# A change to a kernel

A Trainium2 kernel in Tile for eight cores. Each change is traced through the code before it is run; then its result is given, and at the end why.

## The inputs

From the reference program:

~~~python
D_MODEL = 1024
BATCH = 1
SEQ = 1024
DEPTH = 2
MEM_LEN = 256
BRANCH_WIDTH = D_MODEL // 2
N_BRANCH = 3
DA_QK_DIM = 64
DA_V_DIM = 2 * DA_QK_DIM
DA_WIDTH = BRANCH_WIDTH
DA_HEADS = DA_WIDTH // DA_V_DIM
DA_QK_WIDTH = 2 * DA_HEADS * DA_QK_DIM
RW_HEAD = 64
RW_WIDTH = BRANCH_WIDTH
RW_HEADS = RW_WIDTH // RW_HEAD
RW_DECAY_LORA = 64
RW_AAA_LORA = 64
RW_SHIFT_WIDTH = 3 * RW_WIDTH + RW_DECAY_LORA + RW_AAA_LORA
MU_SPLITS = (RW_WIDTH, 2 * RW_WIDTH, 3 * RW_WIDTH, 3 * RW_WIDTH + RW_DECAY_LORA)
CA_HEADS = 4
CA_WIDTH = BRANCH_WIDTH
CA_HEAD_DIM = CA_WIDTH // CA_HEADS
ROPE_THETA = 500000.0
ROPE_FRAC = 4
Q_BLOCK = 128
NORM_EPS = 1e-6
GN_EPS = 64e-5
IN_SIZES = (
    DA_QK_WIDTH, DA_QK_WIDTH, DA_WIDTH, DA_WIDTH,
    RW_WIDTH, RW_WIDTH, RW_WIDTH, RW_DECAY_LORA, RW_AAA_LORA,
    RW_WIDTH,
    CA_WIDTH, CA_WIDTH,
    N_BRANCH * D_MODEL,
)
IN_WIDTH = sum(IN_SIZES)
IN_SPLITS = tuple(sum(IN_SIZES[:i + 1]) for i in range(len(IN_SIZES) - 1))
def setup_float32(seed: int = 0) -> dict:
    key = jax.random.key(0)
    ks = jax.random.split(key, 24)
    L = DEPTH
    n = lambda k, shape, s: s * jax.random.normal(k, shape, jnp.float32)
    return {
        'x': n(ks[0], (BATCH, SEQ, D_MODEL), 1.0),
        'mem': n(ks[1], (BATCH, MEM_LEN, D_MODEL), 1.0),
        'norm_g': 1.0 + n(ks[2], (L, D_MODEL), 0.05),
        'mem_norm_g': 1.0 + n(ks[3], (L, D_MODEL), 0.05),
        'w_in': n(ks[4], (L, D_MODEL, IN_WIDTH), D_MODEL ** -0.5),
        'w_mem_kv': n(ks[5], (L, D_MODEL, 2 * CA_WIDTH), D_MODEL ** -0.5),
        'da_q_norm': 1.0 + n(ks[6], (L, DA_QK_DIM), 0.05),
        'da_k_norm': 1.0 + n(ks[7], (L, DA_QK_DIM), 0.05),
        'da_lambda': n(ks[8], (L, 4, DA_QK_DIM), 0.1),
        'da_subln': 1.0 + n(ks[9], (L, DA_V_DIM), 0.05),
        'rw_mu': jax.random.uniform(ks[10], (L, RW_SHIFT_WIDTH), jnp.float32),
        'rw_w0': -3.0 + n(ks[11], (L, RW_WIDTH), 1.0),
        'rw_w_up': n(ks[12], (L, RW_DECAY_LORA, RW_WIDTH), 0.1),
        'rw_a0': n(ks[13], (L, RW_WIDTH), 0.1),
        'rw_a_up': n(ks[14], (L, RW_AAA_LORA, RW_WIDTH), RW_AAA_LORA ** -0.5),
        'rw_k_k': 0.85 + n(ks[15], (L, RW_WIDTH), 0.05),
        'rw_k_a': 1.0 + n(ks[16], (L, RW_WIDTH), 0.05),
        'rw_r_k': n(ks[17], (L, RW_HEADS, RW_HEAD), 0.1),
        'rw_ln_g': 1.0 + n(ks[18], (L, RW_WIDTH), 0.05),
        'rw_ln_b': n(ks[19], (L, RW_WIDTH), 0.02),
        'ca_q_norm': 1.0 + n(ks[20], (L, CA_HEAD_DIM), 0.05),
        'ca_k_norm': 1.0 + n(ks[21], (L, CA_HEAD_DIM), 0.05),
        'w_branch': n(ks[22], (L, N_BRANCH, BRANCH_WIDTH, D_MODEL), BRANCH_WIDTH ** -0.5),
        'w_out': n(ks[23], (L, D_MODEL, D_MODEL), D_MODEL ** -0.5),
    }
def setup_float32(seed=0):
    import zlib
    import numpy as np
    out = dict(_drawn_inputs(seed))
    spreads = {}
    factors = {'mem_norm_g': 8.0,
     'da_q_norm': 3.146,
     'da_k_norm': 3.028,
     'da_lambda': 3.619,
     'da_subln': 3.262,
     'rw_a0': 3.156,
     'rw_k_k': 3.698,
     'rw_ln_b': 6.058,
     'ca_q_norm': 8.0,
     'ca_k_norm': 8.0}
    for name, (base, spread) in spreads.items():
        noise = np.random.default_rng([zlib.crc32(name.encode()), seed]).standard_normal(out[name].shape)
        drawn = base * np.exp(spread * noise) if base else spread * noise
        out[name] = __import__('jax').numpy.asarray(drawn.astype(out[name].dtype))
    for name, factor in factors.items():
        out[name] = (out[name] * factor).astype(out[name].dtype)
    return out
def setup_inputs():
    return {k: jnp.asarray(v).astype(jnp.bfloat16) for k, v in setup_float32(0).items()}
~~~

## The kernel

This version passes the check below. Parts that the changes do not touch are left out, as marked.

~~~python
import contextlib
import math
import ml_dtypes
import numpy as np
from concourse import bass, mybir
BF = mybir.dt.bfloat16
F32 = mybir.dt.float32
I32 = mybir.dt.int32
F32R = mybir.dt.float32r
AF = mybir.ActivationFunctionType
OP = mybir.AluOpType
AX = mybir.AxisListType
PSUM = bass.MemoryType.PSUM
DBG = [None]
ALL = ("core_a", "core_b", "hbm")
GROUPS = [list(range(8))]
NT = 8
NCH = 5
C = 64
LDC = -0.5 * math.exp(-0.5)
EPS = 1e-6
GN_EPS = 64e-5
# ... lines 23 to 39 left out
    def put(name, a):
        nonlocal off
        a = np.asarray(a, np.float32)
        assert a.shape[0] == 128
        cols[name] = (off, a.shape[1])
        parts.append(a)
        off += a.shape[1]
# ... lines 47 to 50 left out
    same = (p // C) == (f // C)
# ... lines 52 to 78 left out
class Mixer:
    WINDOW, NEED = 3.4, 1.6
    def __init__(self):
        self.now = 0.0
        self.lanes = []
        self.wide = []
    def add(self, gen, at=0.0, bulk=False):
        ln = [gen, self.now + at, bulk]
        self.lanes.append(ln)
        return ln
    def _recent(self):
        self.wide = [w for w in self.wide if w[0] > self.now - self.WINDOW]
        return sum(w[1] for w in self.wide)
    def pump(self, until, only=None):
        while self.now < until:
            if only is not None and only not in self.lanes:
                return
            ready = [ln for ln in self.lanes if ln[1] <= self.now]
            if not ready:
                nxt = min((ln[1] for ln in self.lanes), default=until)
                self.now = min(until, nxt)
                continue
            bulk = [ln for ln in ready if ln[2]]
            rest = [ln for ln in ready if not ln[2]]
            ln = bulk[0] if bulk and (not rest or self._recent() < self.NEED) else rest[0]
            r = next(ln[0], None)
            if r is None:
                self.lanes.remove(ln)
                continue
            cost, sleep = r
            self.now += cost
            if ln[2]:
                self.wide.append((self.now, cost))
            ln[1] = self.now + sleep
    def main(self, gen):
        for cost, gap in gen:
            self.now += cost
            if cost > 1.7:
                self.wide.append((self.now, cost))
            self.pump(self.now + gap)
    def drain(self, ln):
        self.pump(1e9, only=ln)
def kernel(tc, ins, outs):
    nc = tc.nc
    V, S, G, T = nc.vector, nc.scalar, nc.gpsimd, nc.tensor
    dbg = DBG[0] or (lambda n, a: None)
    out = outs[0]
    cst_np, cols, rope_np = _constants()
    cst_d = nc.inline_tensor(cst_np, name="kcst")
    rope_d = nc.inline_tensor(rope_np, name="krope")
    pid = nc.sync.partition_id()
    pida = nc.scalar.partition_id()
    w_in = ins["w_in"]
    mix = Mixer()
    with contextlib.ExitStack() as es:
        one = es.enter_context(tc.sbuf_pool(name="one", bufs=1))
        par = es.enter_context(tc.sbuf_pool(name="par", bufs=2))
        wk = es.enter_context(tc.sbuf_pool(name="wk", bufs=1))
        wch = es.enter_context(tc.sbuf_pool(name="wchp", bufs=NCH))
        sm = es.enter_context(tc.sbuf_pool(name="sm", bufs=2))
        psp = es.enter_context(tc.tile_pool(name="psp", bufs=3, space=PSUM))
        psr = es.enter_context(tc.tile_pool(name="psr", bufs=2, space=PSUM))
        psd = es.enter_context(tc.tile_pool(name="psd", bufs=3, space=PSUM))
        ET = mybir.EngineType
        es.enter_context(tc.manual_schedule(engines={ET.PE, ET.Activation, ET.DVE, ET.SP}))
        def ps_p(dt=F32):
            return psp.tile([128, 512 if dt == F32 else 1024], dt, name="pp")
        def ps_r(dt=F32):
            return psr.tile([128, 512 if dt == F32 else 1024], dt, name="pr")
        def ps_d(dt=F32):
            return psd.tile([128, 512 if dt == F32 else 1024], dt, name="pd")
        ld = nc.sync.dma_start
        lda = nc.scalar.dma_start
        cst = one.tile([128, cst_np.shape[1]], BF, name="cst")
        rope = one.tile([128, 2, NT, 8], F32, name="rope")
        x0 = one.tile([128, 1024], BF, name="x0")
        ld(out=x0[:], in_=ins["x"][0])
        lda(out=cst[:], in_=cst_d[:, :])
        def cc(name):
            o, n = cols[name]
            return cst[:, o : o + n]
        ident = cc("ident")
        ident32 = one.tile([128, 128], F32, name="ident32")
        def bc8(ap2d, n=NT):
            return ap2d.unsqueeze(1).to_broadcast([ap2d.shape[0], n, ap2d.shape[1]])
        def bcl(ap2d, m):
            return ap2d.unsqueeze(2).to_broadcast([ap2d.shape[0], ap2d.shape[1], m])
        def fl(t):
            return t[:].rearrange("p a b -> p (a b)")
        def rsqrt(v, n, scale, eps, tag):
            h = sm.tile([128, n], F32, name="rs_h" + tag)
            y = sm.tile([128, n], F32, name="rs_y" + tag)
            t = sm.tile([128, n], F32, name="rs_t" + tag)
            if eps < 1e-20:
                V.tensor_scalar(h[:], v, -0.5 * scale, -0.5 * eps, OP.mult, OP.min)
            else:
                V.tensor_scalar(h[:], v, -0.5 * scale, -0.5 * eps, OP.mult, OP.add)
            V.tensor_single_scalar(y[:].bitcast(I32), h[:].bitcast(I32), 0x7FFFFFFF, OP.bitwise_and)
            V.tensor_scalar(y[:].bitcast(I32), y[:].bitcast(I32), -0.5, float(0x5F3759DF - (1 << 22)), OP.mult, OP.add)
            for _ in range(3):
                if n == 1:
                    V.tensor_scalar(t[:], y[:], y[:, 0:1], h[:, 0:1], OP.mult, OP.mult)
                else:
                    V.tensor_tensor(t[:], y[:], y[:], OP.mult)
                    V.tensor_tensor(t[:], t[:], h[:], OP.mult)
                V.scalar_tensor_tensor(y[:], t[:], 1.5, y[:], OP.add, OP.mult)
            return y
        def load_params(l, ld, pid):
            q = {}
            def b(name, ap, n):
                t = par.tile([128, n], BF, name="p_" + name)
                ld(out=t[:], in_=ap.partition_broadcast(128))
                q[name] = t
            mu = par.tile([128, 3], BF, name="p_mu")
            G.memset(mu[64:128, 2:3], 0.0)
            ld(out=mu[:, 0:1], in_=ins["rw_mu"][l, 1536:1664].unsqueeze(1))
            for i in range(3):
                src = ins["rw_mu"][l, bass.ds(pid * 64 + 512 * i, 64)].unsqueeze(1)
                ld(out=mu[64 * (i % 2) : 64 * (i % 2) + 64, 1 + i // 2 : 2 + i // 2], in_=src)
            q["mu"] = mu
            up = par.tile([128, 64], BF, name="p_up")
# ... lines 200 to 202 left out
            b0 = par.tile([128, 64], BF, name="p_b0")
# ... lines 204 to 211 left out
            qk = par.tile([128, 128], BF, name="p_qkg")
            ld(out=qk[:, 0:64], in_=ins["da_q_norm"][l].partition_broadcast(128))
            ld(out=qk[:, 64:128], in_=ins["da_k_norm"][l].partition_broadcast(128))
            q["qkg"] = qk
            b("sub", ins["da_subln"][l], 128)
            lam = par.tile([128, 4, 64], BF, name="p_lam")
# ... lines 218 to 220 left out
        def load_ng(l):
            t = par.tile([128, 1024], BF, name="p_ng")
            ld(out=t[:], in_=ins["norm_g"][l].partition_broadcast(128))
            return t
        def cs(dst, l, c0, n):
            ld(out=dst, in_=w_in[l, :, c0 if isinstance(c0, slice) else bass.ds(c0, n)].rearrange("(k p) c -> p k c", p=128))
        def load_rw_w(l):
            rw = one.tile([128, 8, 320], BF, name="w_rw")
            cs(rw[:, :, 0:128], l, slice(3584, 3712), 128)
            for i in range(3):
                cs(rw[:, :, 128 + i * 64 : 192 + i * 64], l, pid * 64 + (2048 + 512 * i), 64)
            return rw
        def load_da_w(l):
            da = one.tile([128, 8, 256], BF, name="w_da")
            cs(da[:, :, 0:64], l, pid * 64, 64)
            cs(da[:, :, 64:128], l, pid * 64 + 512, 64)
            cs(da[:, :, 128:256], l, (pid // 2) * 128 + 1024, 128)
            return da
        order = []
        for l in range(2):
            for n, o in (("zb", 3712), ("za", 1536), ("q", 4224), ("zc", 4736)):
                order.append(((l, n), w_in[l, :, o : o + 512], BF))
            for j in (4, 5, 0, 1, 2, 3):
                order.append(((l, "g", j), w_in[l, :, 5248 + 512 * j : 5760 + 512 * j], BF))
            for n in (2, 0, 1):
                if l == 0 and n == 2:
                    for i in range(2):
                        order.append(((l, "b", n, i), ins["w_branch"][l, n, 256 * i : 256 * i + 256], F32R))
                else:
                    order.append(((l, "b", n, 0), ins["w_branch"][l, n], BF))
            for i in range(2):
                if l == 0:
                    order.append(((l, "o", i), ins["w_out"][l, 512 + 256 * i : 768 + 256 * i], F32R))
                else:
                    order.append(((l, "o", i), ins["w_out"][l, 512 * i : 512 * i + 512], BF))
        keys = [o[0] for o in order]
        loaded = {}
        gate = [None]
        def prefetch(upto):
            while len(loaded) < min(upto, len(order)):
                key, src, dt = order[len(loaded)]
                t = wch.tile([128, 4096 if dt == BF else 2048], dt, name="wch")
                i = (ld if dt == BF else G.dma_start)(
                    out=t[:].rearrange("p (k c) -> p k c", k=src.shape[0] // 128), in_=src.rearrange("(k p) c -> p k c", p=128)
                )
                if gate[0] is not None:
                    tc.add_manual_dep(
                        i.ins, gate[0], mybir.DependencyInfo(mybir.DependencyClass.Sync, mybir.DependencyReason.DATA), reason="after the gather"
                    )
                    gate[0] = None
                loaded[key] = t
        hold = [0]
        def used(key):
            hold[0] = max(hold[0], keys.index(key) + 1 + NCH)
            prefetch(hold[0])
        def norm_and_send(x_ap, ng, l, parts=None):
            junk = wk.tile([128, 1024], BF, name="junk", tag="dsq")
            ssq = sm.tile([128, 2], F32, name="ssq")
            for j in range(2):
                js = slice(j * 512, j * 512 + 512)
                S.activation(junk[:, js], x_ap[:, js], AF.Square, accum_out=ssq[:, j : j + 1])
            s1 = sm.tile([128, 1], F32, name="ssq1")
            V.tensor_tensor(s1[:], ssq[:, 0:1], ssq[:, 1:2], OP.add)
            rn = rsqrt(s1[:], 1, 1.0 / 1024, EPS, "1")
            h = wk.tile([128, 1024], BF, name="h", tag="loT")
            hl = one.tile([128, 8, 128], BF, name="hl")
            for j in range(2):
                js = slice(j * 512, j * 512 + 512)
                V.scalar_tensor_tensor(h[:, js], x_ap[:, js], rn[:, 0:1], ng[:, js], OP.mult, OP.mult)
                pt = ps_p(BF)
                for k in range(4):
                    T.transpose(pt[:, k * 128 : k * 128 + 128], h[:, j * 512 + k * 128 : j * 512 + k * 128 + 128], ident)
                e = S.activation(hl[:, 4 * j : 4 * j + 4, :].rearrange("p a b -> p (a b)"), pt[:, 0:512], AF.Copy)
            hT = one.tile([128, 8, 1032], BF, name="hT")
            V.memset(hT[:, :, 7:8], 0.0)
            view = hT[:, :, 8:1032].rearrange("p k (r t) -> p k r t", r=8)
            with tc.collective(replica_groups=GROUPS, shared_outs=[view], sems=1) as co:
                (recv,) = co.sems
                co.remote_dma_broadcast_einops(view, hl[:], remote_sem=recv, repeat="R p k t -> S p k R t")
                co.wait_inc(recv, 16, acquire=[view])
            gate[0] = e.ins.name
            def low_part():
                h32 = wk.tile([128, 1024], F32, name="h32", tag="qk")
                hlo = wk.tile([128, 1024], BF, name="hlo", tag="rkT")
                for j in range(2):
                    js = slice(j * 512, j * 512 + 512)
                    V.scalar_tensor_tensor(h32[:, js], x_ap[:, js], rn[:, 0:1], ng[:, js], OP.mult, OP.mult)
                    V.tensor_tensor(hlo[:, js], h32[:, js], h[:, js], OP.subtract)
                yield
                ll = one.tile([128, 8, 128], BF, name="ll")
                pt = ps_p(BF)
                for k in range(8):
                    T.transpose(pt[:, k * 128 : k * 128 + 128], hlo[:, k * 128 : k * 128 + 128], ident)
                e = S.activation(fl(ll), pt[:], AF.Copy)
                lo = None
                if l == 0:
                    gate[0] = e.ins.name
                    lo = one.tile([128, 8, 1024], BF, name="lo", tag="allm")
                    lv = lo[:].rearrange("p k (r t) -> p k r t", r=8)
                    with tc.collective(replica_groups=GROUPS, shared_outs=[lv], sems=1) as co:
                        (recv,) = co.sems
                        co.remote_dma_broadcast_einops(lv, ll[:], remote_sem=recv, repeat="R p k t -> S p k R t")
                        co.wait_inc(recv, 16, acquire=[lv])
                yield ll, lo
            return hT, hl, low_part()
        mem = {}
        def mem_load(after):
            lg = (pid // 4)
            hd = (pid % 4)
            memt = wk.tile([128, 2, 1024], BF, name="memt", tag="xf")
            i = ld(out=memt[:], in_=ins["mem"][0].rearrange("(a p) d -> p a d", p=128))
            tc.add_manual_dep(i.ins, after, mybir.DependencyInfo(mybir.DependencyClass.Sync, mybir.DependencyReason.DATA), reason="after the gather")
            g = wk.tile([128, 1024], BF, name="memg", tag="yT")
            ld(out=g[:], in_=ins["mem_norm_g"][bass.ds(lg, 1)][0].partition_broadcast(128))
            wkv = wk.tile([128, 8, 256], BF, name="wkv", tag="brA")
            for j in range(2):
                ld(
                    out=wkv[:, :, j * 128 : j * 128 + 128],
                    in_=ins["w_mem_kv"][bass.ds(lg, 1), :, bass.ds(hd * 128 + 512 * j, 128)][0].rearrange("(k p) c -> p k c", p=128),
                )
            gq = wk.tile([128, 2, 128], BF, name="memgq")
            ld(out=gq[:, 0, :], in_=ins["ca_q_norm"][bass.ds(lg, 1)][0].partition_broadcast(128))
            ld(out=gq[:, 1, :], in_=ins["ca_k_norm"][bass.ds(lg, 1)][0].partition_broadcast(128))
            mem.update(memt=memt, g=g, wkv=wkv, gq=gq)
        def mem_lane():
            memt, g, wkv, gq = (mem[n] for n in ("memt", "g", "wkv", "gq"))
            ssq = sm.tile([128, 2], F32, name="mssq")
            mT = wk.tile([128, 8, 256], BF, name="mT", tag="brB")
            mL = wk.tile([128, 8, 256], BF, name="mL")
            junk = wk.tile([128, 1024], BF, name="junk", tag="yc")
            for a in range(2):
                S.activation(junk[:], memt[:, a, :], AF.Square, accum_out=ssq[:, a : a + 1])
            rn = rsqrt(ssq[:], 2, 1.0 / 1024, EPS, "2")
            yield 0, 4.0
            for a in range(2):
                h = wk.tile([128, 1024], BF, name="mh", tag="cP")
                hlo = wk.tile([128, 1024], BF, name="mhlo", tag="cPT")
                for j in range(2):
                    js = slice(j * 512, j * 512 + 512)
                    h32 = wk.tile([128, 512], F32, name="mh32", tag="cqT")
                    V.scalar_tensor_tensor(h32[:], memt[:, a, js], rn[:, a : a + 1], g[:, js], OP.mult, OP.mult)
                    S.activation(h[:, js], h32[:], AF.Copy)
                    V.tensor_tensor(hlo[:, js], h32[:], h[:, js], OP.subtract)
                yield 0, 4.0
                for src, dst in ((h, mT), (hlo, mL)):
                    pt = ps_p(BF)
                    for j in range(8):
                        T.transpose(pt[:, j * 128 : j * 128 + 128], src[:, j * 128 : j * 128 + 128], ident)
                    S.activation(dst[:, :, a * 128 : a * 128 + 128], pt[:].rearrange("p (a b) -> p a b", a=8), AF.Copy)
                    yield 0.55, 0.5
            yield 0, 1.0
            pk = ps_p()
            for a in range(2):
                for m, src in enumerate((mT, mL)):
                    for k in range(8):
                        T.matmul(pk[:, a * 256 : a * 256 + 256], src[:, k, a * 128 : a * 128 + 128], wkv[:, k, :], start=k == 0 and m == 0, stop=k == 7 and m == 1)
                    yield 0.9, 0
            kv = wk.tile([128, 2, 256], F32, name="kv", tag="cqT")
            S.activation(kv[:].rearrange("p a b -> p (a b)"), pk[:], AF.Copy)
            ks = sm.tile([128, 2], F32, name="mks")
            for a in range(2):
                S.activation(junk[:, 0:128], kv[:, a, 0:128], AF.Square, accum_out=ks[:, a : a + 1])
            rk = rsqrt(ks[:], 2, 1.0 / 128, EPS, "2")
            gg = wk.tile([128, 128], F32, name="gg")
            V.tensor_tensor(gg[:], gq[:, 0, :], gq[:, 1, :], OP.mult)
            kn = wk.tile([128, 2, 128], F32, name="kn", tag="cP")
            for a in range(2):
                V.scalar_tensor_tensor(kn[:, a, :], kv[:, a, 0:128], rk[:, a : a + 1], gg[:], OP.mult, OP.mult)
            snd = wk.tile([128, 512], F32R, name="memsnd", tag="yT")
            yield 0, 6.0
            pt = ps_p()
            for a in range(2):
                T.transpose(pt[:, a * 128 : a * 128 + 128], kn[:, a, :], ident32[:])
            V.tensor_copy(snd[:, 0:256], pt[:, 0:256])
            V.tensor_copy(snd[:, 256:512].rearrange("p (a b) -> p a b", a=2), kv[:, :, 128:256])
            while "dalo" not in flags:
                yield 0.01, 1.0
            allm = one.tile([128, 8, 512], F32R, name="allm")
            with tc.collective(replica_groups=GROUPS, shared_outs=[allm[:]], sems=1) as co:
                (recv,) = co.sems
                co.remote_dma_broadcast_einops(allm[:], snd[:], remote_sem=recv, repeat="R p f -> S p R f")
                co.wait_inc(recv, 16, acquire=[allm[:]])
            yield 0.3, 12.0
            flags["allm"] = allm
        flags = {}
        def rw_main(l, q, w, hT, res):
            f = fl
            mu32 = sm.tile([128, 3], F32, name="mu32")
            V.tensor_copy(mu32[:], q["mu"][:])
            om = sm.tile([128, 3], F32, name="om32")
            V.tensor_scalar(om[:], mu32[:], -1.0, 1.0, OP.mult, OP.add)
            tiles = {}
            def proj(g, M, hf):
                pw = ps_r()
                for k in range(8):
                    T.matmul(pw[0:M, :], w[:, k, g * 128 : g * 128 + M], hT[:, k, 8 + 512 * hf : 520 + 512 * hf], start=k == 0, stop=k == 7)
                if hf == 0:
                    pS = wk.tile([128, 1026], F32, name="pS%d" % g, tag="pS" + "aba"[g])
                    V.memset(pS[:, 0:1], 0.0)
                    dst = wk.tile([128, 1024], BF, name=("loT", "rkT", "vT")[g])
# ... lines 421 to 425 left out
            for hf in range(2):
                loT = proj(0, 128, hf)
                S.activation(loT[0:64, hf * 512 : hf * 512 + 512], loT[0:64, hf * 512 : hf * 512 + 512], AF.Tanh)
                yield 1.75, 0
            for hf in range(2):
                rkT = proj(1, 128, hf)
                yield 1.75, 0
            th = []
            for j in range(2):
                pw = ps_r()
                T.matmul(pw[:], cc("ones")[j * 64 : j * 64 + 1, :], bc8(q["b0"][j * 64 : j * 64 + 1, :]), start=True, stop=False, skip_group_check=True)
                for i in range(NT):
                    T.matmul(
                        pw[:, i * 64 : i * 64 + 64],
                        loT[j * 64 : j * 64 + 64, i * 128 : i * 128 + 128],
                        q["up"][j * 64 : j * 64 + 64, :],
                        start=False,
# ... lines 443 to 445 left out
                t = wk.tile([128, NT, 64], F32 if j == 0 else BF, name="th%d" % j)
                S.activation(f(t), pw[:], AF.Tanh, scale=0.5)
                th.append(t)
                if j == 0:
                    sg = wk.tile([128, NT, 64], BF, name="sg")
# ... lines 451 to 455 left out
            E = {}
# ... lines 457 to 460 left out
            rk = wk.tile([128, NT, 128], BF, name="rk")
            pt = ps_r(BF)
            for i in range(NT):
                T.transpose(pt[:, i * 128 : i * 128 + 128], rkT[:, i * 128 : i * 128 + 128], ident)
            V.tensor_copy(rk[:].rearrange("p a b -> p (a b)"), pt[:])
            r, k = rk[:, :, 0:64], rk[:, :, 64:128]
            for n, pp, sc in (("E1", pci, LDC), ("Ei", pci, -LDC), ("E0", pce, LDC)):
                E[n] = wk.tile([128, NT, 64], BF, name=n)
                S.activation(f(E[n]), pp[:], AF.Exp, scale=sc)
            yield 0.55, 0
            kk = wk.tile([128, NT, 64], BF, name="kk")
            kka = wk.tile([128, NT, 64], BF, name="kka", tag="RkT")
            k1 = wk.tile([128, NT, 64], BF, name="k1", tag="bon")
            G.tensor_tensor(kka[:], k, bc8(q["ka"][:]), OP.mult)
            G.tensor_tensor(k1[:], k, kka[:], OP.subtract)
            tmp = wk.tile([128, NT, 64], BF, name="tmp")
            V.tensor_tensor(kk[:], k, bc8(q["kk"][:]), OP.mult)
            V.tensor_tensor(tmp[:], kk[:], kk[:], OP.mult)
            s8 = sm.tile([128, NT], F32, name="s8")
# ... lines 480 to 482 left out
            cat = wk.tile([128, 4, NT, 64], BF, name="cat", tag="pSa")
            at, rt, bt, kt = (cat[:, j] for j in range(4))
            am = wk.tile([128, NT, 64], BF, name="am")
# ... lines 486 to 493 left out
            fch = wk.tile([128, NT], F32, name="fch")
            S.activation(fch[:], pf[:, 0:NT], AF.Exp, scale=LDC)
            yield 0.8, 0
            v = wk.tile([128, NT, 64], BF, name="v")
# ... lines 498 to 503 left out
            ab = wk.tile([128, NT, 64], BF, name="ab", tag="k2")
            V.tensor_tensor(ab[:], am[:], kk[:], OP.mult)
            V.tensor_tensor(bt, ab[:], E["Ei"][:], OP.mult)
            xT = wk.tile([128, 4, 4, 128], BF, name="xT", tag="pSb")
# ... lines 508 to 525 left out
            k2 = wk.tile([128, NT, 64], BF, name="k2", tag="k2b")
# ... lines 527 to 531 left out
            def chT(j, i, h):
                p = (i % 2) * 64
                return xT[p : p + 64, i // 2, j, h * 64 : h * 64 + 64]
            def chT2(i, h):
                p = (i % 2) * 64
                return xT[p : p + 64, i // 2, 0:2, h * 64 : h * 64 + 64]
            def amat(jl, jr, mname, name, tag=None):
                t = wk.tile([128, NT, 64], BF, name=name, tag=tag or name)
# ... lines 540 to 551 left out
            def amat2(jl, names):
                ts = [wk.tile([128, NT, 64], BF, name=n, tag=g) for n, g in names]
# ... lines 554 to 567 left out
            def v3(p):
                return p[:].rearrange("p (a b) -> p a b", a=NT)
            def masked(p, mname, name, tag=None):
                t = wk.tile([128, NT, 64], BF, name=name, tag=tag or name)
                V.tensor_tensor(t[:], v3(p), bc8(cc(mname)), OP.mult)
                return t
            LT = amat(2, 0, "m_su", "LT")
            D = amat(0, 2, "lv1", "D0")
            yield 1.1, 0
            DT = wk.tile([128, NT, 64], BF, name="DT0")
# ... lines 578 to 582 left out
            def per_chunk(fn):
                for i in range(NT):
                    for h in range(2):
                        fn(i, slice(h * 64, h * 64 + 64), slice(i * 64, i * 64 + 64))
            Z = wk.tile([128, NT, 128], BF, name="Z", tag="loT")
# ... lines 588 to 590 left out
            for s in (2, 4, 8, 16, 32):
                px = ps_r()
                per_chunk(lambda i, hs, fs: T.matmul(px[hs, fs], LT[hs, i, :], D[hs, i, :], start=True, stop=True))
                X = masked(px, "lv%d" % s, "X", "E1")
                yield 0.55, 0
# ... lines 596 to 598 left out
                elif s == 4:
                    pg = ps_r()
                    per_chunk(lambda i, hs, fs: T.matmul(pg[hs, fs], AkT[hs, i, :], v[hs, i, :], start=True, stop=True))
                    S.activation(Z[:, :, 64:128], v3(pg), AF.Copy)
                    yield 0.55, 0.3
# ... lines 604 to 608 left out
                if s != 32:
                    pd = ps_r()
                    per_chunk(lambda i, hs, fs: T.matmul(pd[hs, fs], DT[hs, i, :], X[hs, i, :], start=True, stop=True))
                    D2 = wk.tile([128, NT, 64], BF, name="D%d" % s, tag=("kk", "am")[s.bit_length() % 2])
                    V.tensor_tensor(D2[:], v3(pd), D[:], OP.add)
                    D = D2
                pdt = ps_r()
                per_chunk(lambda i, hs, fs: T.matmul(pdt[hs, fs], X[hs, i, :], DT[hs, i, :], start=True, stop=True))
                DT2 = wk.tile([128, NT, 64], BF, name="DT%d" % s, tag=("tmp", "th1")[s.bit_length() % 2])
                V.tensor_tensor(DT2[:], v3(pdt), DT[:], OP.add)
                DT = DT2
                yield (1.1, 0.3) if s != 32 else (0.55, 0.9)
            WU = wk.tile([128, NT, 128], BF, name="WU", tag="rkT")
# ... lines 622 to 630 left out
            pp_ = ps_r()
            per_chunk(lambda i, hs, fs: T.matmul(pp_[hs, fs], WU[hs, i, 0:64], bt[hs, i, :], start=True, stop=True))
            PT = wk.tile([128, NT, 64], BF, name="PT", tag="Ei")
            V.tensor_tensor(PT[:], v3(pp_), bc8(cc("id64")), OP.add)
# ... lines 635 to 646 left out
            M = wk.tile([128, NT, 64], BF, name="M")
# ... lines 648 to 650 left out
            RW = wk.tile([128, NT, 64], BF, name="RW", tag="E0")
            yl = wk.tile([128, NT, 64], F32, name="yl", tag="th0")
            def side():
                prw = ps_r()
                def rwm(i, hs, fs):
                    T.matmul(prw[hs, fs], WU[hs, i, 0:64], RbT[hs, i, :], start=True, stop=False)
                    T.matmul(prw[hs, fs], rt[hs, i, :], cc("id64")[hs], start=False, stop=True)
                def ylm(i, hs, fs):
                    T.matmul(pl[hs, fs], RbT[hs, i, :], WU[hs, i, 64:128], start=True, stop=False)
                    T.matmul(pl[hs, fs], RkT[hs, i, :], v[hs, i, :], start=False, stop=True)
                def some(fn, i0):
                    for i in range(i0, i0 + 2):
                        for h in range(2):
                            fn(i, slice(h * 64, h * 64 + 64), slice(i * 64, i * 64 + 64))
# ... lines 665 to 674 left out
            tmp2 = wk.tile([128, NT, 64], BF, name="tmp2", tag="AkT")
            bon = wk.tile([128, NT, 64], BF, name="bon")
            G.tensor_tensor(tmp2[:], r, k2[:], OP.mult)
            G.tensor_tensor(tmp2[:], tmp2[:], bc8(q["rk"][:]), OP.mult)
            y = wk.tile([128, NT, 64], F32, name="y", tag="vT")
            ysq = wk.tile([128, NT, 64], BF, name="ysq", tag="D0")
            yb = wk.tile([128, NT, 64], BF, name="yb", tag="DT0")
            snd = wk.tile([128, NT, 64], BF, name="rwsnd", tag="LT")
            def gnorm(h0):
# ... lines 684 to 692 left out
                mean = sm.tile([128, 4], F32, name="mean")
# ... lines 694 to 700 left out
                var = sm.tile([128, 4], F32, name="var")
# ... lines 702 to 710 left out
            for c in range(1, 2 * NT - 1):
# ... lines 712 to 718 left out
                if c == 5:
                    bs = sm.tile([128, NT], F32, name="bs")
# ... lines 721 to 735 left out
            rec = one.tile([128, NT, 64], BF, name="rwrec")
# ... lines 737 to 742 left out
        def da_lane(l, q, wd, hT, lo, res):
            hp = l == 0
            QD = F32 if hp else BF
            qk = wk.tile([128, NT, 2, 64], QD, name="qk")
            vv = wk.tile([128, NT, 128], BF, name="vv")
            for i2 in range(4):
                pw = ps_d()
                for d in range(2):
                    i = 2 * i2 + d
                    for k in range(8):
                        if k == 4:
                            yield 0.55, 0
                        T.matmul(pw[:, d * 256 : d * 256 + 256], hT[:, k, 8 + 128 * i : 136 + 128 * i], wd[:, k, :], start=k == 0, stop=k == 7 and not hp, skip_group_check=hp)
                    if hp:
                        for k in range(8):
                            T.matmul(pw[:, d * 256 : d * 256 + 128], lo[:, k, 128 * i : 128 * i + 128], wd[:, k, 0:128], start=False, stop=k == 7, skip_group_check=True)
                    yield 1.1 if hp else 0.55, 0
                p3 = pw[:].rearrange("p (a b) -> p a b", a=2)
                S.activation(qk[:, 2 * i2 : 2 * i2 + 2].rearrange("p a b c -> p a (b c)"), p3[:, :, 0:128], AF.Copy)
                S.activation(vv[:, 2 * i2 : 2 * i2 + 2, :], p3[:, :, 128:256], AF.Copy)
            res["proj_done"] = True
            flags["dalo"] = True
            if l == 0:
                res["w_da"] = load_da_w(1)
            sq = wk.tile([128, 2 * NT, 64], BF, name="dsq")
            S.activation(sq[:].rearrange("p a b -> p (a b)"), qk[:].rearrange("p a b c -> p (a b c)"), AF.Square)
            ss = sm.tile([128, 2 * NT], F32, name="dss")
            V.tensor_reduce(ss[:], sq[:], AX.X, OP.add)
# ... lines 771 to 773 left out
            rq = sm.tile([128, NT], F32, name="drq")
            V.tensor_scalar(rq[:], rn2[:, :, 0], 0.125, None, OP.mult)
            yield 0, 1.0
            V.tensor_tensor(qk[:].rearrange("p a b c -> p a (b c)"), qk[:].rearrange("p a b c -> p a (b c)"), bc8(q["qkg"][:]), OP.mult)
            V.tensor_tensor(qk[:, :, 1], qk[:, :, 1], bcl(rn2[:, :, 1], 64), OP.mult)
            yield 0, 1.0
            rt = [wk.tile([128, NT, 8], F32, name="rope%d" % j) for j in range(4)]
            for j in range(2):
                t1, t2 = qk[:, :, j, 0:8], qk[:, :, j, 8:16]
                c_, s_ = rope[:, 0], rope[:, 1]
                V.tensor_tensor(rt[0][:], t1, c_, OP.mult)
# ... lines 785 to 791 left out
            qkT = wk.tile([64, 2, 1024], F32R if hp else BF, name="qkT")
            per = 4
            for i0 in range(0, NT, per):
                pt = ps_d(QD)
                for i in range(per):
                    T.transpose(pt[:, i * 128 : i * 128 + 128], qk[:, i0 + i].rearrange("p a b -> p (a b)"), ident32[:] if hp else ident)
                V.tensor_copy(qkT[:, 0, i0 * 128 : (i0 + per) * 128], pt[0:64, 0 : per * 128])
                S.activation(qkT[:, 1, i0 * 128 : (i0 + per) * 128], pt[64:128, 0 : per * 128], AF.Copy)
                yield 0.55 if hp else 0.3, 0
            yield 0, 1.2
            snd = wk.tile([128, NT, 128], BF, name="dasnd", tag="dsq")
            st = {}
            def score(i):
                n = (i + 1) * 128
                pss = []
                mx = sm.tile([128, 2], F32, name="dmx")
# ... lines 808 to 820 left out
                nb = sm.tile([128, 1], F32, name="dnb")
                V.scalar_tensor_tensor(nb[:], mx[:, 0:1], -1.0, rq[:, i : i + 1], OP.mult, OP.mult)
                P = wk.tile([128, 1024], BF, name="dP", bufs=2)
                sums = sm.tile([128, 2], F32, name="dsum")
                for b, (ps_, w) in enumerate(pss):
                    S.activation(P[:, b * 512 : b * 512 + w], ps_[:, 0:w], AF.Exp, bias=nb[:], scale=rq[:, i : i + 1], accum_out=sums[:, b : b + 1])
                rs = sm.tile([128, 1], F32, name="drs", bufs=4)
# ... lines 828 to 832 left out
            def trans(i):
                n = (i + 1) * 128
                P = st[i][0]
# ... lines 836 to 838 left out
                PT = wk.tile([128, 1024], BF, name="dPT", bufs=2)
# ... lines 840 to 845 left out
            def pv(i):
                P, rs, PT = st.pop(i)
                po = ps_p()
                for j in range(i + 1):
                    T.matmul(po[:, 0:128], PT[:, j * 128 : j * 128 + 128], vv[:, j, :], start=j == 0, stop=j == i)
                S.activation(snd[:, i, :], po[:, 0:128], AF.Copy, scale=rs[:])
                return 0.07 * (i + 1)
            tp, tt = {}, {}
            for step in range(NT + 2):
                if step < NT:
                    c = score(step)
                    tp[step] = mix.now + c + 1.6 + 0.3 * (step + 1)
                    yield c, 0
                if 0 <= step - 2 < NT:
                    yield 0, max(0.0, tt[step - 2] - mix.now)
                    yield pv(step - 2), 0
                if 0 <= step - 1 < NT:
                    yield 0, max(0.0, tp[step - 1] - mix.now)
                    c = trans(step - 1)
                    tt[step - 1] = mix.now + c + 0.5 + 0.12 * step
                    yield c, 0
            if l == 0:
                dbg("dasnd", snd[:])
            rec = one.tile([128, NT, 128], BF, name="darec")
            with tc.collective(replica_groups=GROUPS, shared_outs=[rec[:]], sems=1) as co:
                (recv,) = co.sems
                co.remote_dma_broadcast_einops(rec[:], snd[:], remote_sem=recv, rearrange="R p S f -> S p R f")
                co.wait_inc(recv, 16, acquire=[rec[:]])
            res["da"] = rec
            yield 0.3, 6.0
            res["da_here"] = True
        def chunk_w(key):
            prefetch(keys.index(key) + 1)
            return loaded[key]
        def local_lane(l, q, hl, low, res):
            z = {}
            qc = None
            ll = None
            for n in ("zb", "za", "q", "zc"):
                w = chunk_w((l, n))
                if n == "q":
                    if l == 1:
                        ll = next(low)[0]
                    else:
                        ll = low
                hs = (hl, ll) if n == "q" or (n == "zc" and l == 0) else (hl,)
                pw = ps_p()
                for m, h in enumerate(hs):
                    for k in range(8):
                        T.matmul(pw[:], h[:, k, :], w[:, k * 512 : k * 512 + 512], start=k == 0 and m == 0, stop=k == 7 and m == len(hs) - 1)
                        if k % 2 and not (k == 7 and m == len(hs) - 1):
                            yield 0.53, 0
                used((l, n))
                if n == "q":
                    qc = wk.tile([128, 512], F32, name="qc")
                    S.activation(qc[:], pw[:], AF.Copy)
                else:
                    zd = F32 if n == "zc" and l == 0 else BF
                    t = wk.tile([128, 512], zd, name="tz")
                    S.activation(t[:], pw[:], AF.Tanh, scale=0.5)
                    z[n] = wk.tile([128, 512], zd, name="s" + n)
                    V.scalar_tensor_tensor(z[n][:], t[:], 1.0, pw[:], OP.add, OP.mult)
                if l == 1 and n == "zb":
                    next(low)
                yield 0.53, 0
            res["szb"] = z["zb"]
            res["qc"], res["z"] = qc, z
            tg = wk.tile([128, 3072], BF, name="tg")
            for j in (4, 5, 0, 1, 2, 3):
                w = chunk_w((l, "g", j))
                pw = ps_p()
                for k in range(8):
                    T.matmul(pw[:], hl[:, k, :], w[:, k * 512 : k * 512 + 512], start=k == 0, stop=k == 7)
                    if k % 2 and k < 7:
                        yield 0.53, 0
                used((l, "g", j))
                S.activation(tg[:, j * 512 : j * 512 + 512], pw[:], AF.Tanh, scale=0.5)
                yield 0.53, 0
            res["tg"] = tg
        def attend_lane(l, q, res):
            while "allm" not in flags or "qc" not in res:
# ... lines 927 to 930 left out
            sq = wk.tile([128, 4, 128], BF, name="csq", tag="tz")
            S.activation(sq[:].rearrange("p a b -> p (a b)"), qc[:], AF.Square)
            ss = sm.tile([128, 4], F32, name="css")
# ... lines 934 to 939 left out
            qT = wk.tile([128, 512], F32R, name="cqT")
            V.tensor_copy(qT[:], pt[:, 0:512])
            yield 0.55, 3.5
            y = wk.tile([128, 512], F32 if l == 0 else BF, name="yc")
            for h2 in range(2):
# ... lines 945 to 948 left out
                mx = sm.tile([128, 2], F32, name="cmx")
                V.tensor_reduce(mx[:], ps_[:].rearrange("p (a b) -> p a b", a=2), AX.X, OP.max)
                nb = sm.tile([128, 2], F32, name="cnb")
                V.scalar_tensor_tensor(nb[:], mx[:], -1.0, rq[:, 2 * h2 : 2 * h2 + 2], OP.mult, OP.mult)
                P = wk.tile([128, 512], F32, name="cP")
                sums = sm.tile([128, 2], F32, name="csum")
# ... lines 955 to 957 left out
                rs = sm.tile([128, 2], F32, name="crs")
# ... lines 959 to 964 left out
                PT = wk.tile([128, 512], F32R, name="cPT")
# ... lines 966 to 982 left out
            yield 0, 0.8
            while "tg" not in res:
                yield 0.01, 0.5
            tg = res["tg"]
            acc = yield from branch(l, 2, y, tg, None)
            sza = z["za"]
            nl, fac = lam_phase(l, q)
            V.scalar_tensor_tensor(sza[:].rearrange("p (a b) -> p a b", a=4), sza[:].rearrange("p (a b) -> p a b", a=4), fac, bc8(q["sub"][:], 4), OP.mult, OP.mult)
            while "da_here" not in res:
                yield 0.01, 0.5
            d4 = res["da"][:].rearrange("p (h c) f -> p h c f", c=2)
            o = wk.tile([128, 4, 128], F32, name="o", tag="qc")
            V.scalar_tensor_tensor(o[:], d4[:, :, 1, :], nl[:], d4[:, :, 0, :], OP.mult, OP.add)
            sq = wk.tile([128, 4, 128], BF, name="osq", tag="tz")
            S.activation(sq[:].rearrange("p a b -> p (a b)"), o[:].rearrange("p a b -> p (a b)"), AF.Square)
            ss = sm.tile([128, 4], F32, name="oss")
            V.tensor_reduce(ss[:], sq[:], AX.X, OP.add)
            rn = rsqrt(ss[:], 4, 1.0 / 128, EPS, "4")
            ya = wk.tile([128, 512], BF, name="ya", tag="cP")
            for h in range(4):
                V.scalar_tensor_tensor(ya[:, h * 128 : h * 128 + 128], o[:, h, :], rn[:, h : h + 1], sza[:, h * 128 : h * 128 + 128], OP.mult, OP.mult)
            if l == 0:
                dbg("ya", ya[:]); dbg("yc", y[:]); dbg("tg", tg[:])
            yield 0, 6.0
            res["acc"] = yield from branch(l, 0, ya, tg, acc)
        def branch(l, n, y, tg, acc, ps=None):
            ps = ps or ps_p
            hp = l == 0 and n == 2
            yT = wk.tile([128, 512], F32R if hp else BF, name="yT")
# ... lines 1012 to 1016 left out
            AD = F32 if l == 0 else BF
            ws = [chunk_w((l, "b", n, i)) for i in range(2 if hp else 1)]
            wr = lambda k: ws[k // 2][:, (k % 2) * 1024 : (k % 2) * 1024 + 1024] if hp else ws[0][:, k * 1024 : k * 1024 + 1024]
            tmp = wk.tile([128, 1024], AD, name="brt", tag="brB") if acc is not None else None
            if acc is None:
                acc = wk.tile([128, 1024], AD, name="acc", tag="brA")
# ... lines 1023 to 1025 left out
            for j in range(2):
                js = slice(j * 512, j * 512 + 512)
                pw = ps()
                for k in range(4):
                    T.matmul(pw[:], yT[:, k * 128 : k * 128 + 128], wr(k)[:, js], start=k == 0, stop=k == 3)
                    if k == 1:
                        yield 0.53, 0
                g = tg[:, n * 1024 + j * 512 : n * 1024 + j * 512 + 512]
                if first:
                    V.scalar_tensor_tensor(acc[:, js], g, 1.0, pw[:], OP.add, OP.mult)
# ... lines 1036 to 1042 left out
        def lam_phase(l, q):
            lam_init = 0.8 - 0.6 * math.exp(-0.3 * l)
            t = sm.tile([128, 2, 64], F32, name="lt")
            l4 = q["lam"][:].rearrange("p (a b) c -> p a b c", a=2)
            V.tensor_tensor(t[:], l4[:, :, 0, :], l4[:, :, 1, :], OP.mult)
            s2 = sm.tile([128, 2], F32, name="ls")
            V.tensor_reduce(s2[:], t[:], AX.X, OP.add)
            e = sm.tile([128, 2], F32, name="le")
            S.activation(e[:], s2[:], AF.Exp)
            nl = sm.tile([128, 1], F32, name="lnl")
# ... lines 1053 to 1055 left out
        def tail(l, x_ap, res, wo_extra):
            tg, acc = res["tg"], res["acc"]
            yb = wk.tile([128, 512], BF, name="ybl", tag="cPT")
            V.scalar_tensor_tensor(yb[:], res["rw"][:].rearrange("p a b -> p (a b)"), 0.5, res["szb"][:], OP.mult, OP.mult)
            if l == 0:
                dbg("ybl", yb[:])
            for _ in branch(l, 1, yb, tg, acc):
                pass
            hp = l == 0
            mT = wk.tile([128, 1024], F32R if hp else BF, name="mgT", tag="pSa")
            for j2 in range(2):
                pt = ps_r(F32 if hp else BF)
                for j in range(4):
                    T.transpose(pt[:, j * 128 : j * 128 + 128], acc[:, j2 * 512 + j * 128 : j2 * 512 + j * 128 + 128], ident32[:] if hp else ident)
                (V.tensor_copy if j2 == 0 else S.copy)(mT[:, j2 * 512 : j2 * 512 + 512], pt[:, 0:512])
            if hp:
                ws = [chunk_w((l, "o", i)) for i in range(2)]
                wr = lambda k: wo_extra[:, k * 1024 : k * 1024 + 1024] if k < 4 else ws[(k - 4) // 2][:, (k % 2) * 1024 : (k % 2) * 1024 + 1024]
            else:
                ws = [chunk_w((l, "o", i)) for i in range(2)]
                wr = lambda k: ws[k // 4][:, (k % 4) * 1024 : (k % 4) * 1024 + 1024]
            last = l == 1
            xn = one.tile([128, 1024], BF, name="xlast", tag="x0") if last else wk.tile([128, 1024], F32, name="xf")
            if last:
                hT = one.tile([128, 8, 1032], BF, name="hT")
            for j in range(2):
                js = slice(j * 512, j * 512 + 512)
                pw = ps_r()
                for k in range(8):
                    T.matmul(pw[:], mT[:, k * 128 : k * 128 + 128], wr(k)[:, js], start=k == 0, stop=k == 7)
                V.scalar_tensor_tensor(xn[:, js], pw[:], 0.5, x_ap[:, js], OP.mult, OP.add)
                if last:
                    ev = hT[:, :, 8 + 512 * j : 520 + 512 * j]
                    with tc.collective(replica_groups=GROUPS, shared_outs=[ev], sems=1) as co:
                        (recv,) = co.sems
                        co.remote_dma_broadcast_einops(ev, xn[:, js], remote_sem=recv, repeat="R p f -> S p R f")
                        co.wait_inc(recv, 16, acquire=[ev])
                    ld(out=out[0, :, js].rearrange("(r p) f -> p r f", p=128), in_=ev)
            return xn
        ng = load_ng(0)
        w_rw = load_rw_w(0)
        V.tensor_copy(ident32[:], ident)
        w_da = load_da_w(0)
        hT, hl, low = norm_and_send(x0[:], ng, 0)
        next(low)
        ll, lo = next(low)
        q = [load_params(0, ld, pid), None]
        ld(out=rope[:].rearrange("p a b c -> p (a b c)"), in_=rope_d[:, :])
        mem_load(gate[0])
        gate[0] = None
        prefetch(NCH)
        x_ap = x0
        w_da1 = w_rw1 = ng1 = None
        for l in range(2):
            res = {}
            if l == 0:
                mix.now = 0.0
                da = mix.add(da_lane(l, q[l], w_da, hT, lo, res), 8.0)
                mix.add(mem_lane(), 20.0)
                lc = mix.add(attend_lane(l, q[l], res))
                mix.add(local_lane(l, q[l], hl, ll, res), 24.0, bulk=True)
            else:
                da = mix.add(da_lane(l, q[l], w_da, hT, lo, res), 9.0)
                lc = mix.add(attend_lane(l, q[l], res))
                mix.add(local_lane(l, q[l], hl, low, res), bulk=True)
                mix.pump(mix.now + 8.0)
            mix.main(rw_main(l, q[l], w_rw, hT, res))
            mix.drain(da)
            if l == 0:
                w_da = res["w_da"]
                w_rw = load_rw_w(1)
                q[1] = load_params(1, ld, pid)
                ng = load_ng(1)
                wo_extra = one.tile([128, 4096], F32R, name="wo_extra", tag="hT")
                G.dma_start(out=wo_extra[:].rearrange("p (k c) -> p k c", k=4), in_=ins["w_out"][0, 0:512].rearrange("(k p) c -> p k c", p=128))
            else:
                wo_extra = None
            mix.drain(lc)
            x_ap = tail(l, x_ap, res, wo_extra)
            if l == 0:
                dbg("x1", x_ap[:])
                hT, hl, low = norm_and_send(x_ap[:], ng, 1)
                for i in range(2):
                    used((0, "o", i))
~~~

## The check

Each version is built for the chip and then run in the instruction-level simulator with its race detector on. The run must end, and the outputs must be finite and agree with the reference within bounds. A version can fail by a data race, a semaphore race, a deadlock, NaN or inf, wrong values, a read of memory that it has not written, or a refusal by the build. The simulator fills memory that was never written with NaN and refuses most reads of bytes that still belong to an earlier tile. Tile gives a tile its slot at its first write; tiles of one tag take their slots in the order in which the code first writes them, while other ready work may be reordered; a deadlock over slots is found when the kernel is built. The race detector takes semaphore waits and drains, with what follows from them, as order. Queue order serves between TensorE's matmuls and transposes, except in the row-tile case below; on another engine it does not order a compute instruction's write after an earlier compute instruction's read, whatever the distance. It also counts as data races, when nothing orders them, two engines on one PSUM bank and 32-partition quadrant, reads included; two matmuls from different row tiles of one tiling mode into one bank and quadrant; and two Pool instructions in which different Q7 cores both read or both write the same 16 partitions, the cores being counted from each operand's start partition. A wait on an engine's compute instruction covers its earlier compute instructions. Most reads of SBUF or PSUM bytes last written under another tensor's name are refused, padding included.

## Change 1, to the kernel above

~~~diff
--- before.py
+++ after.py
@@ -140,7 +140,7 @@
         psr = es.enter_context(tc.tile_pool(name="psr", bufs=2, space=PSUM))
         psd = es.enter_context(tc.tile_pool(name="psd", bufs=3, space=PSUM))
         ET = mybir.EngineType
-        es.enter_context(tc.manual_schedule(engines={ET.PE, ET.Activation, ET.DVE, ET.SP}))
+        es.enter_context(tc.manual_schedule(engines={ET.SP}))
         def ps_p(dt=F32):
             return psp.tile([128, 512 if dt == F32 else 1024], dt, name="pp")
         def ps_r(dt=F32):
@@ -282,7 +282,7 @@
             s1 = sm.tile([128, 1], F32, name="ssq1")
             V.tensor_tensor(s1[:], ssq[:, 0:1], ssq[:, 1:2], OP.add)
             rn = rsqrt(s1[:], 1, 1.0 / 1024, EPS, "1")
-            h = wk.tile([128, 1024], BF, name="h", tag="loT")
+            h = wk.tile([128, 1024], BF, name="h", tag="cP")
             hl = one.tile([128, 8, 128], BF, name="hl")
             for j in range(2):
                 js = slice(j * 512, j * 512 + 512)
@@ -300,8 +300,8 @@
                 co.wait_inc(recv, 16, acquire=[view])
             gate[0] = e.ins.name
             def low_part():
-                h32 = wk.tile([128, 1024], F32, name="h32", tag="qk")
-                hlo = wk.tile([128, 1024], BF, name="hlo", tag="rkT")
+                h32 = wk.tile([128, 1024], F32, name="h32", tag="tg")
+                hlo = wk.tile([128, 1024], BF, name="hlo", tag="cPT")
                 for j in range(2):
                     js = slice(j * 512, j * 512 + 512)
                     V.scalar_tensor_tensor(h32[:, js], x_ap[:, js], rn[:, 0:1], ng[:, js], OP.mult, OP.mult)
@@ -1108,19 +1108,13 @@
         w_da1 = w_rw1 = ng1 = None
         for l in range(2):
             res = {}
+            run = lambda g: [0 for _ in g]
+            run(rw_main(l, q[l], w_rw, hT, res))
+            run(da_lane(l, q[l], w_da, hT, lo, res))
             if l == 0:
-                mix.now = 0.0
-                da = mix.add(da_lane(l, q[l], w_da, hT, lo, res), 8.0)
-                mix.add(mem_lane(), 20.0)
-                lc = mix.add(attend_lane(l, q[l], res))
-                mix.add(local_lane(l, q[l], hl, ll, res), 24.0, bulk=True)
-            else:
-                da = mix.add(da_lane(l, q[l], w_da, hT, lo, res), 9.0)
-                lc = mix.add(attend_lane(l, q[l], res))
-                mix.add(local_lane(l, q[l], hl, low, res), bulk=True)
-                mix.pump(mix.now + 8.0)
-            mix.main(rw_main(l, q[l], w_rw, hT, res))
-            mix.drain(da)
+                run(mem_lane())
+            run(local_lane(l, q[l], hl, low if l else ll, res))
+            run(attend_lane(l, q[l], res))
             if l == 0:
                 w_da = res["w_da"]
                 w_rw = load_rw_w(1)
@@ -1130,7 +1124,6 @@
                 G.dma_start(out=wo_extra[:].rearrange("p (k c) -> p k c", k=4), in_=ins["w_out"][0, 0:512].rearrange("(k p) c -> p k c", p=128))
             else:
                 wo_extra = None
-            mix.drain(lc)
             x_ap = tail(l, x_ap, res, wo_extra)
             if l == 0:
                 dbg("x1", x_ap[:])
~~~

### Trace

1. The hunks, in order.
- `manual_schedule(engines={ET.SP})`: PE, Activation and DVE leave the manual set, so their ready work may be reordered. SP stays in code order.
- `h` moves from tag "loT" to "cP" (2048 B).
- `h32` moves from "qk" to "tg" (4096 B); `hlo` moves from "rkT" to "cPT" (2048 B).
- The layer loop replaces `mix.add`, `mix.pump`, `mix.main` and `mix.drain` by `run`. The code order becomes rw_main, da_lane, mem_lane (l=0 only), local_lane, attend_lane.
- `mix.drain(lc)` goes, so at l=0 attend_lane is written before the loads of `w_rw`, `q[1]`, `ng` and `wo_extra`.

2. Do the Python loops end? `run` exhausts each generator and ignores the yielded pairs.
- mem_lane spins on `"dalo" not in flags`; da_lane has run and executed `flags["dalo"] = True`.
- attend_lane waits for "allm", "qc", "tg" and "da_here". mem_lane sets the first, local_lane the next two, and da_lane ends with `res["da_here"] = True`.
- At l=1 mem_lane does not run, but `flags` is created once outside the layer loop, so "allm" persists.
- `mix.now` stays 0.0; it only feeds `max(0.0, ...)` in yields whose values are dropped.

3. Are the `low` steps still in order? At l=0 both `next(low)` calls come before the loop and `ll` is passed. At l=1 local_lane gets the generator: after "zb" comes `next(low)` (h32, hlo); at "q", after "za", comes `next(low)[0]`, giving `ll`. That is two steps for two yields, and `ll` is written before the q matmuls read it.

4. Is `h` alive when low_part(1) reads it? It is written in norm_and_send(1), then all of rw_main(1) and da_lane(1) are written, then `V.tensor_tensor(hlo[:, js], h32[:, js], h[:, js], OP.subtract)`. In the old tags, `loT` and `Z` of rw_main would need the single slot that `h` keeps until that read, while `hlo` in "rkT" would be first written only after `WU`, which depends on them; that would close a cycle. In "cP" the printed users are `mh`, `kn`, `cP` and `ya`. mem_lane runs only at l=0, and attend_lane(1) comes after local_lane(1). The l=0 `ya` is consumed by branch 0 before tail(0). No printed new owner falls between.

5. The same question for `h32` in "tg". At l=1 the previous owner is tg(0), last read by the branch in tail(0). The next owner, tg(1), is allocated in local_lane after the z loop and after both low steps. `hlo` in "cPT": the previous owner is `ybl` of tail(0); the next is PT in attend_lane(1). The l=0 sequence is hlo, mhlo twice, PT twice, ybl, each finished before its successor. Sizes fit: tg is 3072 × 2 = 6144 B, cP and cPT are 2048 B.

6. Other operands low_part(1) holds for longer: `rn` is tag "rs_y1" in `sm`, two slots, and the printed uses of that tag are norm_and_send alone. `ng` has two par slots and two loads. `x_ap` is "xf", whose other owner `memt` belongs to l=0. All keep their bytes.

7. Cross-lane tags under the new order.
- "allm": `lo` is read in da_lane(0) and `allm` is first written in mem_lane afterwards; both are 16384 B.
- "brA": wkv, then acc. "brB": mT, then brt. "yT": memg, memsnd, yT. "cqT": mh32 four times, kv, cqT. "yc": mem junk, then yc. "qc": qc, then o. "tz": the z tanh tiles, csq, osq.
- mem_lane ends before attend_lane begins, and local_lane ends before csq. Each owner's last access precedes the next owner's first write in code order.

8. Can SP's fixed order form a cycle? Its l=0 sequence: `mem_load`, `prefetch(5)`, `load_da_w(1)` inside da_lane, the wch refills, then `load_rw_w(1)` and the parameters. `load_da_w(1)` waits for da_lane's projection matmuls, written above it. Refill six follows `used((0,"zb"))`, whose hold is 0+1+5 = 6, after the zb matmuls freed slot 0. A middle one, za, raises hold to 7. The last at l=0, `used((0,"o",1))`, is after tail. Chunks are consumed as zb, za, q, zc, gates, b2, b0, b1, o, matching `order`. `wo_extra` in tag "hT" waits for rw_main(0) and da_lane(0), both earlier; hT(1) follows tail(0). Every wait points backwards in the code, so no cycle follows.

9. Does reordering PE spoil PSUM accumulation? The sharpest place is da_lane at l=0: `pw` has d=0 at columns 0–255 and d=1 at 256–511 in one bank. The `lo` matmuls add into columns 0–127 with `start=False`, and then d=1's k=0 has `start=True`. The Trainium skill (PSUM) states that such a first matmul clears the written bits of the whole 2 KiB bank over the quadrants. If d=1 slipped ahead because `lo` arrived after hT, the `lo` matmuls would overwrite d=0's sum, leaving finite wrong q and k. Tile's bank tracker works on whole banks within a tensor and keeps two TensorE instructions of one bank in queue order. On that behaviour d=1 cannot overtake, and the place closes. `pk`, the packed `prw` and the per-chunk groups rest on the same edge.

10. Row tiles: printed `per_chunk` matmuls read partitions `hs` and write `hs`, so rows 0–63 go to quadrants 0–1 and rows 64–127 to 2–3. In the `th` loop, j=0 and j=1 use separate `ps_r()` tiles. `amat` and `amat2` bodies are left out; no guess is made.

11. Engine pairs on a bank and slot reuse: Tile derives these from accesses, not from the manual set, and places the semaphores for the order it chooses. `tc.add_manual_dep` with `gate[0]` still names an ACT instruction already created: `mem_load(gate[0])` at l=0, and the first ungated prefetch after norm_and_send(1). Collectives keep one code order on all eight cores, each with its own `wait_inc` of 16. No semaphore is shared anew.

12. Space: no tag's maximum grows, since `h`, `h32` and `hlo` fit existing owners, and no new tile is added. Operands are the same engines and memories.

13. Weighing: every lane flag is set before it is read, every moved tile lives between owners of its new tag, and SP's order only waits backwards. The riskiest new access is the `lo` accumulation in da_lane(0) with PE no longer in code order; the same-bank ordering of TensorE instructions closes it. The remaining doubt is that ordering and the unseen lines, with wrong values the likeliest failure. The forecast is a pass.

Verdict before the run: it passes the check (chance of passing: 77 in 100).

### Result

The version passed the check.

## Why change 1 passed

A near version deadlocked:

~~~text
concourse.bass_interp.DeadlockException: Deadlock detected!
Tile pS2_2268 (needed by I-2269, InstMemset from kernel.py::419) is waiting for a slot of tag 'pSa' of pool 'wk' (bufs=1); all of that tag's slots are held by pS0_2190.
Tile loT_2192 (needed by I-2194, InstTensorScalarPtr from kernel.py::424) is waiting for a slot of tag 'loT' (without tag= or offset=, a tile's tag is its name) of pool 'wk' (bufs=1); all of that tag's slots are held by h_2151.
Tile pr_2208 (needed by I-2209, InstMatmult from kernel.py::416) is waiting for a slot of tag 'pr' (without tag= or offset=, a tile's tag is its name) of pool 'psr' (bufs=2); all of that tag's slots are held by pr_2181, pr_2196.
[cut]
~~~

From that version to this one:

~~~diff
--- before.py
+++ after.py
@@ -283,5 +283,5 @@
             V.tensor_tensor(s1[:], ssq[:, 0:1], ssq[:, 1:2], OP.add)
             rn = rsqrt(s1[:], 1, 1.0 / 1024, EPS, "1")
-            h = wk.tile([128, 1024], BF, name="h", tag="loT")
+            h = wk.tile([128, 1024], BF, name="h", tag="cP")
             hl = one.tile([128, 8, 128], BF, name="hl")
             for j in range(2):
@@ -301,6 +301,6 @@
             gate[0] = e.ins.name
             def low_part():
-                h32 = wk.tile([128, 1024], F32, name="h32", tag="qk")
-                hlo = wk.tile([128, 1024], BF, name="hlo", tag="rkT")
+                h32 = wk.tile([128, 1024], F32, name="h32", tag="tg")
+                hlo = wk.tile([128, 1024], BF, name="hlo", tag="cPT")
                 for j in range(2):
                     js = slice(j * 512, j * 512 + 512)
~~~

The rewrite writes all of `rw_main` and `da_lane` of a layer before `local_lane`. At l=1 the `low` generator is advanced only inside `local_lane`, so `V.tensor_tensor(hlo[:, js], h32[:, js], h[:, js], OP.subtract)` now comes after the whole of `rw_main(1)`. `h` must keep its single `wk` slot until then.

With `tag="loT"`, and `hlo` in "rkT", that is impossible. `proj(0, ...)` first writes `loT` early in `rw_main(1)`, and that write waits for `h` to be released by a read that the code writes later; tiles of one tag are first written in code order, so that read, which first writes `hlo` in "rkT", waits behind `WU` of `rw_main(1)`, which depends on `loT`. The near version's message shows the first of these waits: `loT_2192` waits for a slot "held by h_2151". The waits for `pS2_2268` and `pr_2208` likely follow from the stalled evacuation of `proj`.

`h = wk.tile([128, 1024], BF, name="h", tag="cP")` removes it, since the printed `cP` owners at l=1 come in `attend_lane`, after both low steps. The shown part of the message names neither `h32` nor `hlo`; `h32` in "tg" and `hlo` in "cPT" also fall between the tail of layer 0 and later layer-1 owners.

In the passing kernel at the top, `local_lane` was a bulk lane started by `mix.pump(mix.now + 8.0)` before `mix.main(rw_main(...))`, which likely put the low steps ahead of `loT`.

On a chip. No chip run of this version is shown, and a pass in the simulator leaves that open.

The trace in hindsight. The forecast was right. Step 4 decided it: it names the cycle of the old tags and the line that closes it. Step 8 holds, but it speaks for SP alone. Its sequence agrees with the code, except that the four F32R chunks of layer 0 and `wo_extra` go out by `G.dma_start` and not on SP, and that the last three refills of layer 0 come after `load_rw_w(1)` and the parameters. The hold values 6 and 7 and the 6144 B, 2048 B and 16384 B of steps 5 and 7 agree as well. In step 11 "the first ungated prefetch" is a slip: that prefetch is the one that takes the gate. Step 9 rests on queue order between TensorE instructions of one bank, and the run raised no wrong values there. Steps 4, 5 and 7 speak only for printed owners; `branch`, `attend_lane` and `amat` are partly left out, and the pass settles that no hidden owner closes a cycle.

To carry over. When interleaved lanes are rewritten to run one after another, list each tile that a late lane still reads from before the lanes, and check that no lane now written earlier first writes another tile of its tag when the tag has no other slot free for it and that read, or the tile it first writes, has to wait for that lane.
